# A change to a kernel

A Trainium2 kernel in raw Bass. Each change is traced through the code before it is run; then its result is given, and at the end why.

## The inputs

From the reference program:

~~~python
D_MODEL = 1024
BATCH = 1
SEQ = 512
DEPTH = 2
CHUNK = 64
Q_BLOCK = 128
DSA_Q_BLOCK = 64
ROPE_THETA = 10000.0
HEAD_DIM = 64
LN_EPS = 1e-5
DIFF_HEADS = 4
DIFF_V_DIM = 2 * HEAD_DIM
DSA_HEADS = 8
IDX_HEADS = 4
DSA_TOPK_MAX = 256
IDX_W_SCALE = (IDX_HEADS * HEAD_DIM) ** -0.5
FOX_HEADS = 8
N_BRANCH = 3
BRANCH_WIDTH = 512
N_EXPERTS = 32
N_GROUPS = 4
EXPERTS_PER_GROUP = N_EXPERTS // N_GROUPS
TOP_K = 2
D_EXPERT = 512
MOE_BLOCK = 128
DEEPNORM_ALPHA = (2 * DEPTH) ** 0.25
DEEPNORM_BETA = (8 * DEPTH) ** -0.25
DIFF_QK_WIDTH = DIFF_HEADS * 2 * HEAD_DIM
DIFF_V_WIDTH = DIFF_HEADS * DIFF_V_DIM
DSA_WIDTH = DSA_HEADS * HEAD_DIM
IDX_Q_WIDTH = IDX_HEADS * HEAD_DIM
FOX_WIDTH = FOX_HEADS * HEAD_DIM
IN_SPLITS = (DIFF_QK_WIDTH, DIFF_QK_WIDTH, DIFF_V_WIDTH,
             DSA_WIDTH, DSA_WIDTH, DSA_WIDTH,
             IDX_Q_WIDTH, HEAD_DIM, IDX_HEADS,
             FOX_WIDTH, FOX_WIDTH, FOX_WIDTH, FOX_HEADS,
             N_BRANCH * D_MODEL)
def setup_inputs(seed: int = 0) -> dict:
    key = jax.random.key(seed)
    ks = jax.random.split(key, 20)
    def nrm(k, shape, scale):
        return jax.random.normal(k, shape, jnp.float32) * scale
    x = nrm(ks[0], (BATCH, SEQ, D_MODEL), 1.0)
    offset = jax.random.randint(ks[1], (BATCH, 1), 0, SEQ, dtype=jnp.int32)
    positions = offset + jnp.arange(SEQ, dtype=jnp.int32)[None, :]
    return {
        'x': x,
        'positions': positions,
        'ln_in_g': 1.0 + nrm(ks[2], (D_MODEL,), 0.02),
        'ln_in_b': nrm(ks[3], (D_MODEL,), 0.02),
        'w_in': nrm(ks[4], (DEPTH, D_MODEL, IN_WIDTH), D_MODEL ** -0.5),
        'b_forget': 3.0 + nrm(ks[5], (DEPTH, FOX_HEADS), 0.5),
        'diff_lam': nrm(ks[6], (DEPTH, 4, HEAD_DIM), 0.1),
        'diff_norm_g': 1.0 + nrm(ks[7], (DEPTH, DIFF_V_DIM), 0.02),
        'w_br': nrm(ks[8], (DEPTH, N_BRANCH, BRANCH_WIDTH, D_MODEL),
                    BRANCH_WIDTH ** -0.5 * DEEPNORM_BETA),
        'w_o': nrm(ks[9], (DEPTH, D_MODEL, D_MODEL), D_MODEL ** -0.5 * DEEPNORM_BETA),
        'ln1_g': 1.0 + nrm(ks[10], (DEPTH, D_MODEL), 0.02),
        'ln1_b': nrm(ks[11], (DEPTH, D_MODEL), 0.02),
        'w_router': nrm(ks[12], (D_MODEL, N_EXPERTS), D_MODEL ** -0.5),
        'b_router': nrm(ks[13], (N_EXPERTS,), 0.01),
        'w_gate': nrm(ks[14], (DEPTH, N_EXPERTS, D_MODEL, D_EXPERT), D_MODEL ** -0.5),
        'w_up': nrm(ks[15], (DEPTH, N_EXPERTS, D_MODEL, D_EXPERT), D_MODEL ** -0.5),
        'w_down': nrm(ks[16], (DEPTH, N_EXPERTS, D_EXPERT, D_MODEL),
                      D_EXPERT ** -0.5 * DEEPNORM_BETA),
        'ln2_g': 1.0 + nrm(ks[17], (DEPTH, D_MODEL), 0.02),
        'ln2_b': nrm(ks[18], (DEPTH, D_MODEL), 0.02),
    }
def setup_inputs(seed=0):
    import zlib
    import numpy as np
    out = dict(_drawn_inputs(seed))
    spreads = {}
    factors = {'diff_norm_g': 3.552}
    for name, (base, spread) in spreads.items():
        noise = np.random.default_rng([zlib.crc32(name.encode()), seed]).standard_normal(out[name].shape)
        drawn = base * np.exp(spread * noise) if base else spread * noise
        out[name] = __import__('jax').numpy.asarray(drawn.astype(out[name].dtype))
    for name, factor in factors.items():
        out[name] = (out[name] * factor).astype(out[name].dtype)
    return out
~~~

## The kernel

This version passes the check below. Parts that the changes do not touch are left out, as marked.

~~~python
import math
from contextlib import ExitStack
import numpy as np
import concourse.bass as bass
from concourse import mybir
ALU = mybir.AluOpType
ACT = mybir.ActivationFunctionType
AX = mybir.AxisListType
F32 = mybir.dt.float32
BF16 = mybir.dt.bfloat16
I32 = mybir.dt.int32
F32R = mybir.dt.float32r
# ... lines 13 to 15 left out
NT = T // P
D = 1024
KD = D // P
DEPTH = 2
# ... lines 20 to 23 left out
ALPHA = (2 * DEPTH) ** 0.25
# ... lines 25 to 50 left out
NTURN = NEXP // EPT
# ... lines 52 to 64 left out
UNIT = PIECE // 4
MAGIC = 12582912.0
PI_LO = 3.1415925
C1, C2 = 6.28125, 0.0019350051879882812
C3 = 2 * math.pi - C1 - C2
class Signal:
    def __init__(self, book, name, sem, turns=NTURN):
        self.book, self.sem, self.turns = book, sem, turns
# ... lines 73 to 76 left out
    def tick(self, key=None, by=1):
        s = self.book.scope
        self.n[s] += by
        if key is not None:
            self.marks[key] = (s, self.n[s])
        return by
# ... lines 83 to 96 left out
    def at(self, key, l=0, i=NTURN - 1):
        s, n = self.marks.get(key, ("pre", 0))
        return self.value(s, n, l, i)
# ... lines 100 to 114 left out
        self.read = read
def trunk(nc, book, ins, out):
# ... lines 117 to 122 left out
    with ExitStack() as ctx:
        def sb(name, shape, dt=F32):
            return ctx.enter_context(nc.sbuf_tensor(name, shape, dt))
        def signal(name, turns=NTURN):
            return Signal(book, name, ctx.enter_context(nc.semaphore(name)), turns)
        ps = ctx.enter_context(nc.psum_tensor("ps", [P, 8, 512], F32))
        bank = [Bank(book, b, ps[:, b, :], ctx.enter_context(nc.semaphore(f"bank{b}_full")),
                     ctx.enter_context(nc.semaphore(f"bank{b}_read"))) for b in range(8)]
# ... lines 131 to 145 left out
        ident = cf[:, 0:P]
# ... lines 147 to 163 left out
        norm_g = sb("norm_g", [P, P])
        iw = sb("iw", [P, NT, IDX_H])
        small = sb("small", [P, 36])
        stats = sb("stats", [P, NT, 2, 6])
        moments = sb("moments", [P, NT, 2])
# ... lines 169 to 203 left out
        ln_params = {key: (scr[:, at:at + D], scr[:, at + D:at + 2 * D]) for key, at in ln_at.items()}
# ... lines 205 to 225 left out
        both = scr[:, RT + 816:RT + 880].bitcast(BF16).rearrange("p (t e) -> p t e", e=NEXP)
# ... lines 227 to 260 left out
        x_land = [signal(f"x_land{t}") for t in range(NT)]
# ... lines 262 to 272 left out
        hT_hi_ready = signal("hT_hi_ready")
        dve_seq = signal("dve_seq")
# ... lines 275 to 305 left out
        h_back = signal("h_back")
# ... lines 307 to 309 left out
        y_stored = [signal(f"y_stored{n}") for n in range(2)]
        ysb_free = [signal(f"ysb_free{n}") for n in range(2)]
# ... lines 312 to 317 stand in the diff
        over_w = signal("over_w")
        over_col = signal("over_col")
# ... lines 320 to 334 left out
        in_slot = {name: n % MRING for n, name in enumerate(pieces)}
# ... lines 336 to 377 left out
        def wait_unit_used(eng, name, q, l):
            key = unit_end(name, q)
            if key is None:
# ... lines 381 to 389 left out
        piece_no = {p_: n for n, p_ in enumerate(PIECES)}
        def expert_slot(e, m):
            return SLOT_OF[piece_no[e, m]]
        def o_bank(br, n):
# ... lines 394 to 399 stand in the diff
            return Q_ORDER[n % NT]
        def tok(t):
            return slice(t * P, (t + 1) * P)
        def two(q):
            return slice(2 * q * P, 2 * (q + 1) * P)
        def half_rows(q):
            return slice(64 * q, 64 * q + 64)
        with nc.Block() as block:
            def over_load(sp, one, j, b):
# ... lines 409 to 411 left out
                for s, w in enumerate((w_gate, w_up, w_down)):
                    src = w[one, bass.ds(e, 1)].rearrange("o q p c -> p (o q c)")
                    sp.dma_start(ring[:, s, :], src).then_inc(over_w.sem, over_w.tick(by=16))
# ... lines 415 to 418 left out
            def alone(eng):
                eng.sem_inc(idle, 1)
# ... lines 421 to 437 left out
            def _(sp):
                book.scope = "pre"
                def index_weights(one, key):
                    s = in_slot["idx"]
                    for src, dst in ((w_in[one, :, COL["iq"]:COL["iw"]], idx_cols[:, :, 0:320]),
                                     (w_in[one, :, COL["ik"]:COL["iw"] + 32], idx_cols[:, :, 320:416]),
                                     (w_in[one, :, COL["ff"]:COL["ff"] + 8], idx_cols[:, :, 416:424])):
                        sp.dma_start(dst, src.rearrange("o (k p) c -> p (o k) c", p=P)).then_inc(
# ... lines 446 to 450 left out
                for t in range(NT):
                    sp.dma_start(h[:, t, :], x[0, tok(t), :]).then_inc(x_land[t].sem, x_land[t].tick("x", 16))
                for src, dst in ((ln_in_g, ln_params["ln0"][0]), (ln_in_b, ln_params["ln0"][1])):
                    sp.dma_start(dst, src.partition_broadcast(P)).then_inc(ln0_land.sem, ln0_land.tick("ln0", 16))
                index_weights(slice(0, 1), "idx pre")
                for src, dst in ((c_bf16, cb[:, :]),
                                 (w_router.rearrange("(k p) e -> p k e", p=P), wr[:, :].rearrange("p (k e) -> p k e", e=NEXP)),
                                 (b_router.partition_broadcast(P), br[:, :])):
                    sp.dma_start(dst, src).then_inc(const_land.sem, const_land.tick("all", 16))
                count_blocks(sp)
                with sp.Fori(0, DEPTH) as l:
# ... lines 462 to 473 left out
                    for n, name in enumerate(pieces):
# ... lines 475 to 477 left out
                        if n == MRING:
                            sp.wait_ge(h_ready.sem, h_ready.start(l))
                            alone(sp)
                            for src, dst in (
# ... lines 482 to 486 left out
                                sp.dma_start(dst, src).then_inc(small_land.sem, small_land.tick("all", 16))
# ... lines 488 to 497 left out
                        for src, dst in parts:
                            sp.dma_start(dst, src).then_inc(land[s].sem, land[s].tick(name, 16))
                    def expert_piece(n, key, cuts=1):
                        e, m = PIECES[n]
                        s, e = expert_slot(e, m), slice(e, e + 1)
                        src = (w_gate, w_up, w_down)[m][one, e].rearrange("o q p c -> p (o q c)")
                        for q in range(cuts):
                            part = slice(q * PIECE // cuts, (q + 1) * PIECE // cuts)
                            sp.dma_start(slots[s][:, part], src[:, part]).then_inc(land[s].sem, land[s].tick(key, 16))
# ... lines 507 to 534 left out
                    for q in range(4):
                        cut = slice(q * UNIT, (q + 1) * UNIT)
                        for w, s in ((w_gate, gate_s), (w_up, up_s)):
                            sp.dma_start(s[:, cut], w[one, last].rearrange("o q p c -> p (o q c)")[:, cut]).then_inc(
                                last_gu[q].sem, last_gu[q].tick("gu", 16))
                    used(piece_ahead(3 * EPT - 1))
                    for q in range(4):
                        cut = slice(q * UNIT, (q + 1) * UNIT)
                        sp.dma_start(down_s[:, cut], w_down[one, last].rearrange("o q p c -> p (o q c)")[:, cut]).then_inc(
                            last_down[q].sem, last_down[q].tick("down", 16))
                    used(LN_LAST)
                    for src, dst in zip((ln2_g, ln2_b), ln_params["ln2"]):
                        sp.dma_start(dst, src[one, :].rearrange("o c -> (o c)").partition_broadcast(P)).then_inc(
                            ln2_land.sem, ln2_land.tick("ln2", 16))
                    used(H_LAST)
                    sp.dma_start(h[:, :, :], h_rows.rearrange("(t p a) c -> p t (a c)", p=P, a=2)).then_inc(
                        h_back.sem, h_back.tick("h", 16))
# ... lines 552 to 567 left out
                for t in range(NT):
                    sp.wait_ge(h_ready.sem, h_ready.at(("ln2", t), DEPTH - 1))
# ... lines 570 to 574 left out
            def _(pe):
                mm = nc.tensor.matmul
                turn = {"pj": 0}
                def free(b, l=0, i=0):
                    pe.wait_ge(bank[b].read, bank[b].full.now(l, i))
                def filled(ins, b, key):
                    book.where[key] = b
                    ins.then_inc(bank[b].full.sem, bank[b].full.tick(key))
                def in_sbuf(b, key, l=0, i=NTURN - 1):
                    pe.wait_ge(bank[b].read, bank[b].full.at(key, l, i))
# ... lines 585 to 591 stand in the diff
                            ins = nc.tensor.transpose(bank[b].t[:, k * P:(k + 1) * P],
                                                      h[:, t, kd * P:(kd + 1) * P], ident)
                        filled(ins, b, (key, t, half))
                def transpose_h(key, l=0):
# ... lines 596 to 602 stand in the diff
                    return mm(out, a[0], b[0], start=False, stop=last)
                def unit(name, q, l):
                    pe.wait_ge(lo_ready.sem, lo_ready.start(l) if unit_no[name, q] < 2 else lo_ready.at((name, q), l))
                    parts = [unit_part(part, name, q) for part in (w_hi, w_lo)]
                    return lambda k, c=slice(None): [part[:, k, c] for part in parts]
                def hT(k, c=slice(None)):
                    return hT_hi[:, k, c], hT_lo[:, k, c]
                def project(key, l, name, q, b=None):
                    if b is None:
# ... lines 612 to 614 left out
                    free(b, l)
# ... lines 616 to 618 left out
                def projected(keys, l, name, first=0):
                    for n, key in enumerate(keys):
# ... lines 621 to 753 left out
                def gated_output(br, l):
                    pe.wait_ge(wbr_ready.sem, wbr_ready.at((br, KB - 1), l))
                    for c in range(KD):
                        free(c % 4, l)
                        for k in range(KB):
# ... lines 759 to 761 left out
                            cut = slice(c * P, (c + 1) * P)
# ... lines 763 to 805 left out
                def route(l):
# ... lines 807 to 830 left out
                    pe.wait_ge(dve_seq.sem, dve_seq.at("places", l))
# ... lines 832 to 872 left out
                def expert_turn(l, i):
# ... lines 874 to 895 left out
                    for e in range(EPT):
# ... lines 897 to 906 left out
                        free(6 + n, l, i)
                        in_sbuf(3 + 2 * n, ("ht", e), l, i)
# ... lines 909 to 911 left out
                def over_block(l, j, b):
# ... lines 913 to 919 left out
                    alone(pe)
                    turn_hidden(0, 3).then_inc(over_ht.sem, over_ht.tick())
# ... lines 922 to 937 stand in the diff
                transpose_h("ln0")
                pe.wait_ge(const_land.sem, const_land.at("all"))
                for b in range(4, 8):
                    pe.sem_inc(bank[b].full.sem, bank[b].full.tick())
                    pe.sem_inc(bank[b].read, 1)
                pe.sem_inc(over_y.sem, over_y.tick())
                count_blocks(pe)
                with pe.Fori(0, DEPTH) as l:
                    book.scope = "layer"
                    for b in range(4):
                        pe.wait_ge(bank[b].read, bank[b].full.now(l))
# ... lines 949 to 959 left out
                    book.scope = "tail"
                    for b in range(8):
# ... lines 962 to 967 stand in the diff
            @block.scalar
            def _(act):
                rope_n = [0]
                split = [0]
                def filled(b, key, l=0, i=NTURN - 1):
                    act.wait_ge(bank[b].full.sem, bank[b].full.at(key, l, i))
                def in_sbuf(b, key, l=0, i=NTURN - 1):
                    act.wait_ge(bank[b].read, bank[b].full.at(key, l, i))
                def copy(dst, b, src, scale=1.0):
                    nc.scalar.activation(dst, src, ACT.Copy, scale=scale).then_inc(bank[b].read, 1)
# ... lines 978 to 984 stand in the diff
                                                                            hT_hi_ready.tick((key, t, half)))
                def split_to(last, l):
# ... lines 987 to 995 left out
                def split_first(when, l=0):
                    s = in_slot["idx"]
                    for q in range(2):
                        act.wait_ge(land[s].sem, land[s].at("idx " + when, l))
                        nc.scalar.activation(unit_part(w_hi, "idx", q), raw_unit("idx", q), ACT.Copy).then_inc(
                            hi_ready.sem, hi_ready.tick((when, q)))
                def take_z(key, l, scale=1.0, after=None):
# ... lines 1003 to 1013 left out
                    ins.then_inc(bank[b].read, 1)
# ... lines 1015 to 1059 left out
                def attention(br, l):
                    first = unit_no[br + "g0", 0]
                    for n in range(NSTEP + 4):
                        if n < NSTEP:
# ... lines 1064 to 1068 left out
                            for j in range(2):
                                b = 2 * (n % 2) + j
                                nc.scalar.activation(pbuf[:, n % 2, j, 0:W], bank[b].t[:, 0:W], ACT.Exp,
                                                     bias=neg_max[n % 2][:, j:j + 1],
                                                     accum_out=psum_row[n % 2][:, j:j + 1]).then_inc(bank[b].read, 1)
# ... lines 1074 to 1110 left out
                def output_parts(l):
# ... lines 1112 to 1117 left out
                    for c in range(KD):
                        act.wait_ge(y_summed.sem, y_summed.at(c, l))
                        nc.scalar.activation(y_hi[:, c, :], y_sum, ACT.Copy).then_inc(
                            y_rounded.sem, y_rounded.tick(c))
                        if c + 1 < KD:
# ... lines 1123 to 1136 stand in the diff
                    rope_n[0] = 0
                    act.wait_ge(h_ready.sem, h_ready.start(l))
                    split[0] = 2
                    for n, key in enumerate(("iq0", "iq1", "ik")):
# ... lines 1141 to 1145 left out
                    for t in range(1, NT):
                        for hd in range(IDX_H):
                            filled(hd, ("logit", t, hd), l)
                            if m >= 2:
                                act.wait_ge(dve_seq.sem, dve_seq.at(("weighed", m - 2), l))
                            nc.scalar.activation(relu[m % 2][:, 0:width(t)], bank[hd].t[:, 0:width(t)],
                                                 ACT.Relu).then_inc(bank[hd].read, 1)
# ... lines 1153 to 1158 left out
                    for t in range(NT):
# ... lines 1160 to 1164 left out
                        if t == NT - 2:
# ... lines 1166 to 1169 left out
                            nc.scalar.activation(aff[:, 0:NT - 1, :], bank[6].t[:, 0:(NT - 1) * NEXP].rearrange(
                                "p (t e) -> p t e", e=NEXP), ACT.Sigmoid).then_inc(bank[6].read, 1)
# ... lines 1172 to 1209 left out
            def _(dve):
                V = nc.vector
                split = [0]
                def link(ins, l=0, i=NTURN - 1, key=None):
                    ins.then_inc(dve_seq.sem, dve_seq.tick(key))
                    dve.wait_ge(dve_seq.sem, dve_seq.now(l, i))
                def filled(b, key, l=0, i=NTURN - 1):
                    dve.wait_ge(bank[b].full.sem, bank[b].full.at(key, l, i))
                def in_sbuf(b, key, l=0, i=NTURN - 1):
                    dve.wait_ge(bank[b].read, bank[b].full.at(key, l, i))
                def split_to(last, l):
                    while split[0] <= unit_no[last]:
                        name, q = units[split[0]]
                        dve.wait_ge(hi_ready.sem, hi_ready.at((name, q), l))
                        V.tensor_tensor(unit_part(w_lo, name, q), raw_unit(name, q),
                                        unit_part(w_hi, name, q).bitcast(F32), ALU.subtract).then_inc(
                            lo_ready.sem, lo_ready.tick((name, q)))
# ... lines 1227 to 1233 stand in the diff
                                        hT_hi[:, dst[0], dst[1]].bitcast(F32), ALU.subtract).then_inc(bank[b].read, 1)
                def split_first(when, l=0):
                    for q in range(2):
                        dve.wait_ge(hi_ready.sem, hi_ready.at((when, q), l))
# ... lines 1238 to 1246 stand in the diff
                    V.bn_aggr(moments[:, t, :], stats[:, t, :, :]).then_inc(dve_seq.sem, dve_seq.tick())
                    dve.wait_ge(dve_seq.sem, dve_seq.now(l))
                    alone(dve)
                    V.tensor_scalar(lameps[:, t:t + 1], moments[:, t, 1:2], EPS, None, ALU.add).then_inc(
                        moments_ready.sem, moments_ready.tick((key, t)))
                def normalise(key, t, l):
# ... lines 1253 to 1260 stand in the diff
                def mixer_norm(l):
                    for t in range(NT):
                        mixer_half(t, 0, l)
                        half_stats(t, 0)
                    for t in range(NT):
                        mixer_half(t, 1, l)
# ... lines 1267 to 1290 stand in the diff
                    V.tensor_tensor(r1, z[r % 2], cos, ALU.mult).then_inc(dve_seq.sem, dve_seq.tick())
                    in_sbuf(zb, src_key, l)
                    link(V.tensor_tensor(r2, z_turned[r % 2], sin, ALU.mult), l)
                    V.tensor_tensor(dst, r1, r2, ALU.add).then_inc(roped.sem, roped.tick(("n", r)))
                    roped.marks[key] = roped.marks[("n", r)]
                    dve.wait_ge(roped.sem, roped.now(l))
                def index_scores(l):
                    m = 0
                    for t in range(1, NT):
                        W = width(t)
                        for hd in range(IDX_H):
                            in_sbuf(hd, ("logit", t, hd), l)
# ... lines 1303 to 1305 left out
                            else:
                                ins = V.scalar_tensor_tensor(score[t], relu[m % 2][:, 0:W], w1, score[t], ALU.mult,
                                                             ALU.add)
# ... lines 1309 to 1339 left out
                def lambdas(l):
                    dve.wait_ge(lam_exp.sem, lam_exp.at("lam", l))
                    link(V.tensor_tensor(lamw[:, 6:7], lamw[:, 5:6], lamw[:, 4:5], ALU.subtract), l)
                    V.tensor_tensor(neg_lam, lamw[:, 6:7], laminit[:, 0:1], ALU.subtract).then_inc(
                        dve_seq.sem, dve_seq.tick())
                    link(V.tensor_scalar(norm_g[:, :], norm_g[:, :], laminit[:, 1:2], None, ALU.mult), l)
                def attention(br, l):
# ... lines 1347 to 1354 left out
                    def normalise(n):
                        W = width(tile_of(n))
                        b = 2 * (n % 2)
                        r = rcp[n % 2]
                        pb = [pbuf[:, n % 2, j, 0:W] for j in range(2)]
                        in_sbuf(b, ("score", br, n, 0), l)
                        in_sbuf(b + 1, ("score", br, n, 1), l)
                        link(V.reciprocal(r, psum_row[n % 2]), l)
                        if br == "d":
                            link(V.tensor_tensor(rcl[n % 2], r[:, 1:2], neg_lam, ALU.mult), l)
                            link(V.tensor_scalar(pb[1], pb[1], rcl[n % 2], None, ALU.mult), l)
                            V.scalar_tensor_tensor(pb[0], pb[0], r[:, 0:1], pb[1], ALU.mult, ALU.add).then_inc(
                                p_ready.sem, p_ready.tick((br, n)))
                        else:
                            for j in range(2):
                                V.tensor_scalar(pb[j], pb[j], r[:, j:j + 1], None, ALU.mult).then_inc(
                                    p_ready.sem, p_ready.tick((br, n)))
                    def take_probs(n):
# ... lines 1373 to 1376 left out
                        V.tensor_copy(ptb[:, n % 2, 512:512 + W], bank[5].t[:, 0:W]).then_inc(bank[5].read, 1)
                    def head_norm(n):
# ... lines 1379 to 1381 left out
                        V.scalar_tensor_tensor(onorm[n % 2], bank[b].t[:, 0:P], rms[n % 2], norm_g[:, :], ALU.mult,
                                               ALU.mult).then_inc(bank[b].read, 1)
                    def low_heads(m):
# ... lines 1385 to 1387 left out
                        V.tensor_tensor(oT_lo[:, at[0], at[1]], bank[b].t[:, 0:P], oT_hi[:, at[0], at[1]].bitcast(F32),
                                        ALU.subtract).then_inc(bank[b].read, 1)
                    def low_branch_weight(k):
                        dve.wait_ge(wbr_rounded.sem, wbr_rounded.at((br, k), l))
                        V.tensor_tensor(wbr_lo(br, k), wbr_raw(br, k), wbr_hi(k).bitcast(F32), ALU.subtract).then_inc(
# ... lines 1393 to 1409 left out
                def last_sum(br, l):
                    def low(c):
                        dve.wait_ge(y_rounded.sem, y_rounded.at(c, l))
                        V.tensor_tensor(y_lo[:, c, :], y_sum, y_hi[:, c, :].bitcast(F32),
                                        ALU.subtract).then_inc(y_ready.sem, y_ready.tick(("y", c)))
                    def low_weight(half, k):
                        dve.wait_ge(wo_rounded.sem, wo_rounded.at((half, k), l))
                        V.tensor_tensor(wo_lo(half, k), wo_raw(half, k), wo_hi(half, k).bitcast(F32),
                                        ALU.subtract).then_inc(wo_ready.sem, wo_ready.tick((half, k)))
                    for c in range(KD):
# ... lines 1420 to 1422 left out
                        V.tensor_tensor(last_prod, gate[:, c, :], bank[b].t, ALU.mult).then_inc(bank[b].read, 1)
# ... lines 1424 to 1434 left out
                def gated_sum(br, l):
                    first = unit_no[br + "g0", 0]
                    for c in range(KD):
# ... lines 1438 to 1443 left out
                        V.tensor_tensor(dst, gate[:, c, :], bank[b].t, ALU.mult).then_inc(bank[b].read, 1)
                        in_sbuf(b, ("br", br, c), l)
                        if br != BRANCHES[0]:
                            V.tensor_tensor(yT[:, c, :], yT[:, c, :], prod, ALU.add).then_inc(
# ... lines 1448 to 1451 left out
                def mixer_half(t, half, l):
                    filled(4 + t, ("m", t, half), l)
                    hh = h[:, t, half * 512:(half + 1) * 512]
                    V.scalar_tensor_tensor(hh, hh, ALPHA, bank[4 + t].t, ALU.mult, ALU.add).then_inc(
                        bank[4 + t].read, 1)
                    in_sbuf(4 + t, ("m", t, half), l)
                def route(l):
                    L = lambda ins: link(ins, l)
                    def N(ins):
                        ins.then_inc(dve_seq.sem, dve_seq.tick())
                    N(V.memset(gsc[:, :, :], NEG))
                    def choose(a, b):
# ... lines 1464 to 1469 left out
                        dve.wait_ge(dve_seq.sem, dve_seq.now(l))
# ... lines 1471 to 1475 left out
                        dve.wait_ge(dve_seq.sem, dve_seq.now(l))
# ... lines 1477 to 1479 left out
                        dve.wait_ge(dve_seq.sem, dve_seq.now(l))
# ... lines 1481 to 1487 left out
                        dve.wait_ge(dve_seq.sem, dve_seq.now(l))
# ... lines 1489 to 1491 left out
                        dve.wait_ge(dve_seq.sem, dve_seq.now(l))
# ... lines 1493 to 1495 left out
                        V.tensor_tensor(both[:, a:b], hot[:, 0, a:b], hot[:, 1, a:b], ALU.add).then_inc(
# ... lines 1497 to 1512 left out
                    V.tensor_scalar(ovc, bank[5].t[:, P:P + NEXP], -0.5 - 0.5 * C, 1.0 / C, ALU.add, ALU.mult).then_inc(
                        bank[5].read, 1)
                    dve.wait_ge(dve_seq.sem, dve_seq.now(l))
# ... lines 1516 to 1518 left out
                    V.scalar_tensor_tensor(first_idx, bank[4].t[:, 0:1], half_less, first_empty, ALU.add, ALU.add).then_inc(
# ... lines 1520 to 1547 left out
                    dve_seq.tick("places", 0)
                    L(V.tensor_tensor(pick2, hot, aff.unsqueeze(1).to_broadcast([P, 2, NT, NEXP]), ALU.mult))
                    L(V.tensor_reduce(wts, pick2, AX.X, ALU.add))
                    L(V.tensor_tensor(wsum[:, 0, :], wts[:, 0, :], wts[:, 1, :], ALU.add))
                    L(V.reciprocal(wsum[:, 1, :], wsum[:, 0, :]))
                    N(V.tensor_tensor(wts_keep[:, :, :], wts, wsum[:, 1:2, :].to_broadcast([P, 2, NT]), ALU.mult))
                def schedule(l):
                    L = lambda ins: link(ins, l)
                    def N(ins):
                        ins.then_inc(dve_seq.sem, dve_seq.tick())
                    L(V.tensor_tensor(ovt, cum[0:1, :].unsqueeze(1).to_broadcast([1, NOV, NEXP]),
                                      iota_c[0:1, 0:NOV].unsqueeze(2).to_broadcast([1, NOV, NEXP]), ALU.is_le))
                    L(V.tensor_reduce(schedf[:, 1:1 + NOV], ovt, AX.X, ALU.add))
# ... lines 1561 to 1566 stand in the diff
                    V.tensor_scalar(empty, at, 0.0, 1e6, ALU.is_equal, ALU.mult).then_inc(dve_seq.sem, dve_seq.tick())
                    link(V.tensor_scalar(second, at, 2.0 * T + 0.5, -2.0 * T, ALU.is_gt, ALU.mult), l)
                    V.scalar_tensor_tensor(y_at, at, half_less, empty, ALU.add, ALU.add).then_inc(bank[5].read, 1)
                    in_sbuf(5, "places", l)
                    V.tensor_tensor(x_idx, y_at, second, ALU.add).then_inc(index_ready.sem, index_ready.tick("x"))
                    V.tensor_copy(y_idx, y_at).then_inc(index_ready.sem, index_ready.tick("y"))
                def diagonals(l):
                    filled(6 + (EPT - 1) % 2, ("y", EPT - 1), l)
                    alone(dve)
                    for t in range(NT):
# ... lines 1577 to 1590 stand in the diff
                count_blocks(dve)
                with dve.Fori(0, DEPTH) as l:
                    book.scope = "layer"
                    split[0] = 2
                    for r, (key, dst) in enumerate((("iq0", iqT[:, 0, :]), ("iq1", iqT[:, 1, :]), ("ik", ikT))):
# ... lines 1596 to 1603 left out
                    V.tensor_scalar(ffx, bank[b_iw].t[FFT:FFT + 8, :], b_f[FFT:FFT + 8, 0:1], None, ALU.add).then_inc(
                        bank[b_iw].read, 1)
                    filled(6, "iw", l)
                    V.tensor_copy(iw[:, :, :], bank[6].t[:, 0:NT * IDX_H].rearrange("p (t c) -> p t c", c=IDX_H)).then_inc(
                        bank[6].read, 1)
                    in_sbuf(6, "iw", l)
                    index_scores(l)
                    for m in range(12):
                        split_to(units[unit_no["fq", 2] + m], l)
                        if m == 0:
# ... lines 1614 to 1616 left out
                            V.tensor_reduce(lamw[:, 2:4], pairs[:, :, 0, :], AX.X, ALU.add).then_inc(
# ... lines 1618 to 1642 left out
                    def rows(e, i=0):
                        n = e % 2
                        filled(n, ("x", e), l, i)
                        V.tensor_copy(xT[n], bank[n].t.rearrange("p (k c) -> p k c", c=C)).then_inc(bank[n].read, 1)
# ... lines 1647 to 1649 left out
                    with dve.Fori(0, NTURN) as i:
                        book.scope = "pair"
                        def hidden(e):
# ... lines 1653 to 1655 left out
                            V.tensor_tensor(hid[n], act_g[n], bank[b].t[C:2 * C, :], ALU.mult).then_inc(bank[b].read, 1)
# ... lines 1657 to 1673 left out
                    def over_block(j, b):
# ... lines 1675 to 1682 left out
                            over_hT.sem, over_hT.tick())
                        dve.wait_ge(over_y.sem, over_y.value("over", 1, 0, b))
# ... lines 1685 to 1692 stand in the diff
                def inverse_roots(key, l=0):
                    for t in range(NT):
                        inverse_root(key, t, l)
                def inverse_root(key, t, l):
                        pool.wait_ge(moments_ready.sem, moments_ready.at((key, t), l))
                        alone(pool)
                        G.tensor_tensor(rstd[:, t:t + 1], lameps[:, t:t + 1], m_half, ALU.pow).then_inc(
                            rstd_ready.sem, rstd_ready.tick((key, t)))
                def norm_params(key, g, b, l):
                    for src, dst in zip((g, b), ln_params[key]):
                        pool.dma_start(dst, src[bass.ds(l, 1), :].rearrange("o c -> (o c)").partition_broadcast(P)
# ... lines 1704 to 1713 left out
                def scatter_rows(n, sig, key=None, idx=None):
                    pool.indirect_dma_start(
                        out=y_halves, out_offset=bass.IndirectOffsetOnAxis(ap=y_now[n] if idx is None else idx, axis=0),
                        in_=ysb[n], in_offset=None,
                        bounds_check=4 * T - 1, oob_is_err=False).then_inc(sig.sem, sig.tick(key, 16))
                book.scope = "pre"
# ... lines 1720 to 1731 left out
                pool.wait_ge(cf_land.sem, cf_land.at("all"))
                alone(pool)
# ... lines 1734 to 1752 stand in the diff
                with pool.Fori(0, DEPTH) as l:
                    book.scope = "layer"
                    for n in range(NSTEP):
                        pool.wait_ge(ssq_ready.sem, ssq_ready.at(n, l))
                        alone(pool)
                        G.tensor_scalar(rms_t[n % 2], ssq[n % 2], 1.0 / P, EPS, ALU.mult, ALU.add).then_inc(
# ... lines 1759 to 1776 left out
                    pool.wait_ge(bank[4].read, bank[4].full.at("first", l))
# ... lines 1778 to 1782 left out
                    with pool.Fori(0, NTURN) as i:
# ... lines 1784 to 1789 left out
                        def store(e):
                            n = e % 2
                            pool.wait_ge(bank[6 + n].read, bank[6 + n].full.at(("y", e), l, i))
# ... lines 1793 to 1867 left out
~~~

## The check

Each version is built for the chip and then run in the instruction-level simulator with its race detector on. The run must end, and the outputs must be finite and agree with the reference within bounds. A version can fail by a data race, a semaphore race, a deadlock, NaN or inf, wrong values, a read of memory that it has not written, or a refusal by the build. The simulator fills memory that was never written with NaN and refuses most reads of bytes that still belong to an earlier tile.

## Change 1, to the kernel above

~~~diff
--- before.py
+++ after.py
@@ -312,6 +312,7 @@
         got_land = [[signal(f"got_land{t}{k}") for k in range(2)] for t in range(NT)]
         weigh_ready = signal("weigh_ready")
         sched_ready = signal("sched_ready")
+        alpha_ready = signal("alpha_ready")
         silu_ready = signal("silu_ready")
         last_gu = [signal(f"last_gu{q}") for q in range(4)]
         last_down = [signal(f"last_down{q}") for q in range(4)]
@@ -394,6 +395,10 @@
             return (5, 7)[n % 2] if br == "d" else 7
         def pt_bank(br, j):
             return 4 if br == "d" else 4 + j
+        def c_bank(t, half):
+            return (4, 6, 0, 2)[t] + half
+        def h_bank(key, t, half):
+            return c_bank(t, half) if key == "ln2" else 2 * (t % 2) + half
         def width(t):
             return (t + 1) * P
         def tile_of(n):
@@ -585,7 +590,7 @@
                 def transpose_tile(key, t, l=0):
                     pe.wait_ge(h_ready.sem, h_ready.at((key, t), l))
                     for half in range(2):
-                        b = 2 * (t % 2) + half
+                        b = h_bank(key, t, half)
                         free(b, l)
                         for k in range(4):
                             kd = 4 * half + k
@@ -596,7 +601,7 @@
                     for t in range(NT):
                         transpose_tile(key, t, l)
                         for _ in range((0, 0, 2, 4)[t]):
-                            mm(bank[6].t, ident, h[:, t, 0:512], start=True, stop=True)
+                            mm(bank[6 if key == "ln0" else c_bank(0, 0)].t, ident, h[:, t, 0:512], start=True, stop=True)
                 def split_product(out, a, b, first, last):
                     mm(out, a[0], b[1], start=first, stop=False)
                     mm(out, a[1], b[0], start=False, stop=False)
@@ -922,16 +927,23 @@
                     pe.wait_ge(over_hT.sem, over_hT.value("over", 1, 0, b))
                     down(0, 2, 6).then_inc(over_y.sem, over_y.tick())
                     pe.wait_ge(over_ye.sem, over_ye.value("over", 1, 0, b))
+                def residual(t, l):
+                    pe.wait_ge(alpha_ready.sem, alpha_ready.at("alpha", l))
+                    pe.wait_ge(h_back.sem, h_back.at("h", l))
+                    alone(pe)
+                    for half in range(2):
+                        b = c_bank(t, half)
+                        free(b, l)
+                        mm(bank[b].t, norm_g[:, :], h[:, t, half * 512:(half + 1) * 512], start=True, stop=False)
                 def returned(t, l):
                     pe.wait_ge(weigh_ready.sem, weigh_ready.at("diagonals", l))
                     alone(pe)
                     for half in range(2):
-                        b = 4 + 2 * (t % 2) + half
-                        free(b, l)
+                        b = c_bank(t, half)
                         for k in range(2):
                             pe.wait_ge(got_land[t][k].sem, got_land[t][k].at("y", l))
                             ins = mm(bank[b].t, weigh[:, 2 * t + k, :], got[t][k][:, half * 512:(half + 1) * 512],
-                                     start=(k == 0), stop=(k == 1))
+                                     start=False, stop=(k == 1))
                         filled(ins, b, ("c", t, half))
                 book.scope = "pre"
                 pe.wait_ge(cf_land.sem, cf_land.at("all"))
@@ -962,6 +974,8 @@
                         pe.wait_ge(bank[b].read, bank[b].full.now(l))
                     overflow(pe, l, lambda j, b: over_block(l, j, b))
                     for t in range(NT):
+                        residual(t, l)
+                    for t in range(NT):
                         returned(t, l)
                     with pe.If(l < DEPTH - 1):
                         transpose_h("ln2", l)
@@ -978,7 +992,7 @@
                 def take_hT(key, l=0, tiles=range(NT)):
                     for t in tiles:
                         for half in range(2):
-                            b = 2 * (t % 2) + half
+                            b = h_bank(key, t, half)
                             filled(b, (key, t, half), l)
                             nc.scalar.activation(hT_hi[:, 4 * half:4 * half + 4, tok(t)], bank[b].t.rearrange(
                                 "p (k c) -> p k c", c=P), ACT.Copy).then_inc(hT_hi_ready.sem,
@@ -1123,14 +1137,15 @@
                             round_weight(0, c + 1)
                         round_weight(1, c)
                 book.scope = "pre"
+                take_hT("ln0", tiles=range(0, 2))
+                split_first("pre")
+                take_hT("ln0", tiles=range(2, NT))
                 act.wait_ge(angle_ready.sem, angle_ready.at("angles"))
                 for table, angle in ((cos, angle_c), (sin, angle_s)):
                     for q in range(2):
                         for g in range(2):
                             ins = nc.scalar.activation(table[half_rows(g), two(q)], angle[half_rows(q), :], ACT.Sin)
                 ins.then_inc(act_seq.sem, act_seq.tick("trig"))
-                split_first("pre")
-                take_hT("ln0")
                 count_blocks(act)
                 with act.Fori(0, DEPTH) as l:
                     book.scope = "layer"
@@ -1227,7 +1242,7 @@
                         split[0] += 1
                 def take_hT(key, t, l):
                     for half in range(2):
-                        b = 2 * (t % 2) + half
+                        b = h_bank(key, t, half)
                         dst = slice(4 * half, 4 * half + 4), tok(t)
                         dve.wait_ge(hT_hi_ready.sem, hT_hi_ready.at((key, t, half), l))
                         V.tensor_tensor(hT_lo[:, dst[0], dst[1]], bank[b].t.rearrange("p (k c) -> p k c", c=P),
@@ -1238,9 +1253,9 @@
                         V.tensor_tensor(unit_part(w_lo, "idx", q), raw_unit("idx", q),
                                         unit_part(w_hi, "idx", q).bitcast(F32), ALU.subtract).then_inc(
                             lo_ready.sem, lo_ready.tick((when, q)))
-                def half_stats(t, half):
-                    V.bn_stats(stats[:, t, half, :], h[:, t, half * 512:(half + 1) * 512]).then_inc(
-                        dve_seq.sem, dve_seq.tick())
+                def half_stats(t, half, src=None):
+                    V.bn_stats(stats[:, t, half, :], h[:, t, half * 512:(half + 1) * 512] if src is None else src
+                               ).then_inc(dve_seq.sem, dve_seq.tick())
                 def moments_done(key, t, l):
                     dve.wait_ge(dve_seq.sem, dve_seq.now(l))
                     alone(dve)
@@ -1253,8 +1268,16 @@
                     if t == 0:
                         landed = dict(ln0=ln0_land, ln1=ln_land, ln2=ln2_land)[key]
                         dve.wait_ge(landed.sem, landed.at(key, l))
-                    link(V.scalar_tensor_tensor(h[:, t, :], h[:, t, :], moments[:, t, 0:1], ln_params[key][0],
-                                                ALU.subtract, ALU.mult), l)
+                    if key == "ln2":
+                        for half in range(2):
+                            b, cut = c_bank(t, half), slice(half * 512, (half + 1) * 512)
+                            V.scalar_tensor_tensor(h[:, t, cut], bank[b].t, moments[:, t, 0:1], ln_params[key][0][:, cut],
+                                                   ALU.subtract, ALU.mult).then_inc(bank[b].read, 1)
+                        for half in range(2):
+                            in_sbuf(c_bank(t, half), ("c", t, half), l)
+                    else:
+                        link(V.scalar_tensor_tensor(h[:, t, :], h[:, t, :], moments[:, t, 0:1], ln_params[key][0],
+                                                    ALU.subtract, ALU.mult), l)
                     dve.wait_ge(rstd_ready.sem, rstd_ready.at((key, t), l))
                     V.scalar_tensor_tensor(h[:, t, :], h[:, t, :], rstd[:, t:t + 1], ln_params[key][1],
                                            ALU.mult, ALU.add).then_inc(h_ready.sem, h_ready.tick((key, t)))
@@ -1267,24 +1290,34 @@
                         half_stats(t, 1)
                         moments_done("ln1", t, l)
                         normalise("ln1", t, l)
-                def layer_norm(key, l, source):
-                    for t in range(NT + 2):
+                def input_norm():
+                    for t in range(NT):
+                        dve.wait_ge(x_land[t].sem, x_land[t].at("x"))
+                        for half in range(2):
+                            half_stats(t, half)
+                        moments_done("ln0", t, 0)
+                    for t in range(NT + 1):
+                        if t < NT:
+                            normalise("ln0", t, 0)
+                        if t == NT:
+                            split_first("pre")
+                        if t >= 1:
+                            take_hT("ln0", t - 1, 0)
+                def returned_norm(l):
+                    for t in range(NT + 3):
                         if t < NT:
                             for half in range(2):
-                                source(t, half)
-                                half_stats(t, half)
-                            moments_done(key, t, l)
+                                b = c_bank(t, half)
+                                filled(b, ("c", t, half), l)
+                                half_stats(t, half, bank[b].t)
+                            moments_done("ln2", t, l)
                         if 1 <= t < NT + 1:
-                            normalise(key, t - 1, l)
-                        if t > 1 and key == "ln0":
-                            if t == NT + 1:
-                                split_first("pre")
-                            take_hT(key, t - 2, l)
-                        elif t > 1:
+                            normalise("ln2", t - 1, l)
+                        if t > 2:
                             with dve.If(l < DEPTH - 1):
-                                if t == NT + 1:
+                                if t == NT + 2:
                                     split_first("next", l)
-                                take_hT(key, t - 2, l)
+                                take_hT("ln2", t - 3, l)
                 def rope(r, key, src_key, dst, l):
                     zb = book.where.get(src_key, 0)
                     dve.wait_ge(z_ready.sem, z_ready.at(r, l))
@@ -1561,6 +1594,8 @@
                     L(V.tensor_scalar(schedf[:, 1:1 + NOV], schedf[:, 1:1 + NOV], float(NEXP - 1), None, ALU.min))
                     L(V.tensor_copy(schedf[:, 0:1], cum[0:1, NEXP - 1:NEXP]))
                     V.tensor_copy(sched[:, :], schedf).then_inc(sched_ready.sem, sched_ready.tick("sched"))
+                    V.tensor_scalar(norm_g[:, :], ident, ALPHA, None, ALU.mult).then_inc(
+                        alpha_ready.sem, alpha_ready.tick("alpha"))
                 def indices(l):
                     filled(5, "places", l)
                     at = bank[5].t[:, 0:NBLK]
@@ -1577,14 +1612,8 @@
                         for k in range(2):
                             ins = V.tensor_scalar(weigh[:, 2 * t + k, :], ident, wts_keep[:, k, t:t + 1], None, ALU.mult)
                     ins.then_inc(weigh_ready.sem, weigh_ready.tick("diagonals"))
-                def returned_half(t, half, l):
-                    b = 4 + 2 * (t % 2) + half
-                    filled(b, ("c", t, half), l)
-                    hh = h[:, t, half * 512:(half + 1) * 512]
-                    V.scalar_tensor_tensor(hh, hh, ALPHA, bank[b].t, ALU.mult, ALU.add).then_inc(bank[b].read, 1)
-                    in_sbuf(b, ("c", t, half), l)
                 book.scope = "pre"
-                layer_norm("ln0", 0, lambda t, half: dve.wait_ge(x_land[t].sem, x_land[t].at("x")))
+                input_norm()
                 dve.wait_ge(act_seq.sem, act_seq.at("trig"))
                 dve.wait_ge(const_land.sem, const_land.at("all"))
                 dve.wait_ge(pool_seq.sem, pool_seq.at("zeros"))
@@ -1685,8 +1714,7 @@
                         V.tensor_copy(ysb[0], bank[6].t).then_inc(over_ye.sem, over_ye.tick())
                     overflow(dve, l, over_block)
                     diagonals(l)
-                    dve.wait_ge(h_back.sem, h_back.at("h", l))
-                    layer_norm("ln2", l, lambda t, half: returned_half(t, half, l))
+                    returned_norm(l)
             @block.gpsimd
             def _(pool):
                 G = nc.gpsimd
@@ -1734,19 +1762,17 @@
                 angle(G.tensor_scalar(angle_s, angle_s, inv_freq, None, ALU.mult))
                 angle(G.tensor_scalar(turns, angle_s, 1 / (2 * math.pi), MAGIC, ALU.mult, ALU.add))
                 angle(G.tensor_scalar(turns, turns, MAGIC, None, ALU.subtract))
-                for c in (C1, C2, C3):
+                inverse_root("ln0", 0, 0)
+                for t, c in enumerate((C1, C2, C3)):
                     angle(G.tensor_scalar(angle_c, turns, -c, None, ALU.mult))
+                    inverse_root("ln0", t + 1, 0)
                     angle(G.tensor_tensor(angle_s, angle_s, angle_c, ALU.add))
-                inverse_root("ln0", 0, 0)
                 angle(G.tensor_scalar(angle_c, angle_s, math.pi / 2, None, ALU.add))
                 angle(G.tensor_scalar(turns, angle_c, math.pi, -2 * math.pi, ALU.is_gt, ALU.mult))
-                inverse_root("ln0", 1, 0)
                 angle(G.tensor_tensor(angle_c, angle_c, turns, ALU.add))
                 angle(G.tensor_scalar(angle_c, angle_c, -PI_LO, PI_LO, ALU.max, ALU.min))
                 G.tensor_scalar(angle_s, angle_s, -PI_LO, PI_LO, ALU.max, ALU.min).then_inc(
                     angle_ready.sem, angle_ready.tick("angles"))
-                for t in range(2, NT):
-                    inverse_root("ln0", t, 0)
                 pool.wait_ge(const_land.sem, const_land.at("all"))
                 alone(pool)
                 count_blocks(pool)
~~~

### Trace

**Step 1. The hunks in order.**
- New semaphore `alpha_ready`.
- `c_bank(t, half)` gives tile 0 banks 4,5; tile 1 banks 6,7; tile 2 banks 0,1; tile 3 banks 2,3. `h_bank` is `c_bank` for ln2, else `2 * (t % 2) + half`.
- `transpose_tile` uses `h_bank`.
- The filler matmuls in `transpose_h` go to bank 6 for ln0 and to `c_bank(0, 0)` = 4 for ln2.
- New `residual` on PE: `norm_g` times `h` into all eight banks, start=True. `returned` loses `free(b, l)` and uses start=False throughout.
- The tail calls `residual` for four tiles, then `returned`.
- ACT `take_hT` uses `h_bank`. In the prologue, hT tiles 0,1, `split_first` and tiles 2,3 now come before the Sin table.
- DVE `take_hT` uses `h_bank`, `half_stats` takes a PSUM source, and `normalise` for ln2 reads the banks and writes `h`.
- `layer_norm` becomes `input_norm` and `returned_norm`. The latter runs NT + 3 trips and takes hT three tiles behind.
- `schedule` writes ALPHA times `ident` into `norm_g` and ticks `alpha_ready`. `returned_half` and the DVE wait on `h_back` go.
- Pool interleaves the four `inverse_root` calls with the angle chain.

**Step 2. Prologue order, a possible deadlock.** DVE computes moments for tiles 0 to 3 with no wait on Pool. Pool then does root 0, and roots 1, 2, 3 on the three trips of `for t, c in enumerate((C1, C2, C3))`. All four are covered once each, in rising order.

DVE then does normalise 0; normalise 1, take 0; normalise 2, take 1; normalise 3, take 2; split_first, take 3. ACT does hT 0, hT 1, split_first, hT 2, hT 3. PE needs take 0 before tile 2 enters banks 0,1, and take 0 needs only ACT's tile 0. Take 2 needs ACT past split_first, which waits only on the `idx` load from SP. DVE's split_first needs ACT's split_first, which is earlier. There is no cycle. The Sin table waits on `angle_ready`, which depends on Pool and so, loads apart, on DVE moments only. Whether the angle scratch shares bytes with hT lies in left-out lines.

**Step 3. `norm_g` as the scaled identity.** It is `[P, P]` F32, and so is the `ident` slice. DVE writes it in `schedule`, after `head_norm` has read it on the same engine, and `residual` waits with `pe.wait_ge(alpha_ready.sem, alpha_ready.at("alpha", l))`. The wait `h_back.at("h", l)` moved from DVE to PE, so the reload of `h` is ordered before the matmul read. DVE then writes `h` only after `filled(b, ("c", t, half), l)`. That fill is a later matmul, and the Trainium skill's TensorE page says matmuls complete in program order, so the residual read has ended.

Next-layer reload of `norm_g`: its line is left out. The printed SP wait `h_ready.start(l)` would cover it if it stands there, since `h_ready` follows ln2.

**Step 4. Accumulation.** For tile 0, half 0: residual into bank 4 with start=True, stop=False; then two matmuls with start=False, the last with stop. Tile 2 does the same in bank 0. Each of the eight (t, half) pairs owns one bank, so no start clears another group's bits. The sum is ALPHA*h + w0*got0 + w1*got1, the old value. `free` has moved to `residual`, ahead of the first write. The overflow blocks use banks outside this count, but each ends with PE waiting `over_ye.value("over", 1, 0, b)`.

**Step 5. ln2 reads of PSUM.** `bn_stats` reads one PSUM input and adds no read tick. Each half's `scalar_tensor_tensor` has one PSUM tensor, an SBUF pointer scalar and an SBUF tensor, and increments `bank[b].read` once against the one `full` tick. `in_sbuf` for both halves then orders the write of `h` before the multiply by `rstd`. The operands are legal and the counts agree.

**Step 6. ln2 transposes by hand, layer 0 (`l < DEPTH - 1` holds).** DVE trips:
- t=0: stats 0.
- t=1: stats 1, normalise 0.
- t=2: stats 2, normalise 1.
- t=3: stats 3, normalise 2, then `take_hT("ln2", 0, l)`.
- t=4: normalise 3, take 1.
- t=5: take 2.
- t=6: split_first, take 3.

PE:
- Tile 0: waits h_ready(0), frees 4,5 (read by normalise 0), transposes into 4,5 and ticks full. No fillers.
- Tile 1: the same in 6,7, no fillers.
- Tile 2: waits h_ready(("ln2", 2)), frees 0,1, transposes into 0,1. Then two fillers `mm(bank[6 if key == "ln0" else c_bank(0, 0)].t, ident, h[:, t, 0:512], start=True, stop=True)` into bank 4.

Is bank 4 finished by then? It holds tile 0's transposed first half. ACT copies it to `hT_hi`, and DVE subtracts from it in `take_hT("ln2", 0)` on trip 3.

**Step 7. Search for an order between the filler and those reads.** The fillers have no `free(4)` or other wait. The last waits ahead of them on PE are h_ready of tile 2 and the read counts of banks 0 and 1, all met by normalise 2. DVE issues normalise 2 before `take_hT("ln2", 0)`, so those events say nothing about the read of bank 4. ACT's `hT_hi_ready` goes to DVE, and PE does not wait on it here.

DVE's read of bank 4, whose completion increments `bank[4].read`, is therefore unordered with the matmul write. That take becomes ready on DVE just as PE starts on tile 2, so the two also come close in time. The Trainium skill's PSUM page says a TensorE write beside a VectorE read in one bank and quadrant is a collision. If the filler lands first, `hT_lo` gets raw `h` minus `hT_hi`, which is wrong data too.

**Step 8. Does the old target close this?** For ln0 the filler goes to bank 6, while transposes use 0 to 3, so the prologue is clean. For ln2 the new map gives every bank a live transpose, and bank 4 is the one whose take lags. Tile 3's four fillers have the same gap: h_ready(3) comes after take 0 is issued on DVE, but that is issue order, with no wait on `bank[4].read`.

**Step 9. Remaining waits.** In the last layer there are no transposes and no takes, under the matching `If` on PE and DVE. The tick order of `full` in banks 4 to 7 is c then ln2, each with one read tick. Nothing hangs on the printed lines.

**Step 10. Weighing.** The earliest fault found is in layer 0's tail. The fillers write bank 4 while DVE's `take_hT("ln2", 0)` may still read it, and no semaphore lies between them on any schedule. A race detector should report it before the outputs are compared, so wrong values rank second. The forecast is a data race on PSUM bank 4.

Verdict before the run: it fails with a data race (chance of passing: 4 in 100).

### Result

The version failed with a data race.

~~~text
PsumBankConflict: PSUM bank conflict (core 0): PE WRITE(ps) and the earlier Activation READ(ps) both use PSUM bank 4, partitions 0-31, and nothing orders them: the earlier instruction is Activation instruction #578 and engine PE is only synchronized with Activation instructions through #577.
Prior Instruction I-9536 : ACT Activation wait:S[bank4_full]>=R[Activation_tmp_9533] out=[dt.float32r@hT_hi_set:[[4096, 128], [512, 4], [1, 128]]] in=[dt.float32@ps_set+2048:[[4096, 128], [1, 512]], 0, 1, 0] func=ActivationFunctionType.Copy  update:S[hT_hi_ready]++1
Current Instruction I-7404 :  PE Matmult out=[dt.float32@ps_set+2048:[[4096, 128], [1, 512]]] in=[dt.float32@h_set+2048:[[4096, 128], [1, 512]], dt.float32@cf_set:[[268, 128], [1, 128]]] start_tensor_calc=True stop_tensor_calc=True tile_size=(128, 128) tile_position=(0, 0) 
~~~

## Trying a fix

Steps 6 and 7 found it. The write is tile 2's filler (`h_set+2048`, PSUM bank 4); the message names Activation #578, tile 0's copy into `hT_hi`, beside DVE's read. PE reaches only #577. Before tile 2's fillers, PE must wait for bank 4's final read.

~~~diff
--- before.py
+++ after.py
@@ -601,4 +601,6 @@
                     for t in range(NT):
                         transpose_tile(key, t, l)
+                        if key == "ln2" and t == 2:
+                            free(c_bank(0, 0), l)
                         for _ in range((0, 0, 2, 4)[t]):
                             mm(bank[6 if key == "ln0" else c_bank(0, 0)].t, ident, h[:, t, 0:512], start=True, stop=True)
~~~

The wait needs bank 4's read tick from `take_hT("ln2", 0, l)`, which itself follows `hT_hi_ready` from Activation, so both reads precede the fillers; tile 3's follow in PE order. DVE issues that take after normalise 2 and before normalise 3, neither needing these fillers, so no cycle appears. The counts stay unchanged. The residual risk is a later fault: banks 4 to 7 now carry transposes into layer 1, whose first uses are partly left out. Chance of passing: 80 in 100.

The patched version passed the check.

The pass confirms that PE now waits until bank 4 has been read before tile 2's fillers, and that layer 1 follows cleanly in the simulator; the patched version was not run on a chip. The patch cures the fault; only the freedom to start these fillers before tile 0's first take is given up. "PE must wait for bank 4's final read" is too strong: fillers sent to the tile's own bank, after its `free` and before its transposes, would need no such wait.

## Why change 1 failed

The rule stands in the Trainium skill's PSUM page: accesses to one bank and quadrant by TensorE and another engine need a semaphore between them. Before the change the fillers had bank 6 and the transposes banks 0 to 3; bank 6's last reader, `returned_half(3, 0, l)`, was waited for before `h_ready` of tile 2. A chip is exposed too, to a collision or to raw `h` in `hT_hi`, if timing lets the two meet (not run).

The trace in hindsight. The forecast was right, and step 7 decided it. It followed DVE's subtract as the colliding read, while the message names ACT's copy, which step 7 touched only with "PE does not wait on it here". Both reads were unordered with tile 2's fillers, and the run reported the ACT one.

Step 8 is wrong in "bank 4 is the one whose take lags": every ln2 take runs at t - 3, and bank 4 stands out only because the fillers go there. Its "same gap" for tile 3 is wrong too. DVE passes the wait for ACT's copy and issues its own read of bank 4 before normalise 3. Instructions of one engine complete in order here, as the single `weigh_ready` tick on the last of the `diagonals` writes assumes, so PE's wait for `h_ready` of tile 3 covers both reads. Only tile 2's fillers were exposed.

Steps 2 and 3 left the angle scratch and the `norm_g` reload to unseen lines; the patched version passed with both unchanged.

To carry over. When a change moves PSUM results to other banks, check every warm-up or filler matmul that writes a bank whose output nobody reads: semaphores must order it after all readers of what that bank now holds, copies on both ACT and DVE included. A wait on a later event that covers those reads is enough.
